# A change to a kernel

A Trainium2 kernel in raw Bass. Each change is traced through the code before it is run; then its result is given, and at the end why.

## The inputs

From the reference program:

~~~python
D_MODEL = 1024
BATCH = 1
SEQ = 1024
DEPTH = 1
HEAD_DIM = 64
FOX_HEADS = 8
FOX_WIDTH = FOX_HEADS * HEAD_DIM
MLSTM_HEADS = 8
MLSTM_QK_DIM = 32
MLSTM_V_DIM = 64
MLSTM_QK_WIDTH = MLSTM_HEADS * MLSTM_QK_DIM
MLSTM_V_WIDTH = MLSTM_HEADS * MLSTM_V_DIM
MIX_WIDTH = FOX_WIDTH + MLSTM_V_WIDTH
CONV_WIDTH = 4
FOX_BLOCK = 128
MLSTM_CHUNK = 64
SPLIT_WIDTHS = (FOX_WIDTH, FOX_WIDTH, FOX_WIDTH, FOX_HEADS,
                MLSTM_QK_WIDTH, MLSTM_QK_WIDTH, MLSTM_V_WIDTH,
                MLSTM_HEADS, MLSTM_HEADS, MLSTM_V_WIDTH)
IN_PROJ_WIDTH = sum(SPLIT_WIDTHS)
N_EXPERTS = 32
TOP_K = 4
D_EXPERT = D_MODEL
SWIGLU_ALPHA = 1.702
SWIGLU_LIMIT = 7.0
MOE_BLOCK = 128
NORM_EPS = 1e-5
kernel_name = "hymba_fox_mlstm_moe_layer"
_drawn_inputs = setup_inputs
def setup_inputs(seed: int = 0) -> dict:
    key = jax.random.key(seed)
    ks = jax.random.split(key, 20)
    n = jax.random.normal
    L = DEPTH
    return {
        "x": n(ks[0], (BATCH, SEQ, D_MODEL), jnp.float32),
        "attn_norm_w": 1.0 + 0.02 * n(ks[1], (L, D_MODEL), jnp.float32),
        "w_in": n(ks[2], (L, D_MODEL, IN_PROJ_WIDTH), jnp.float32) * D_MODEL ** -0.5,
        "fox_f_bias": 3.0 + 0.5 * n(ks[3], (L, FOX_HEADS), jnp.float32),
        "fox_q_norm_w": 1.0 + 0.02 * n(ks[4], (L, HEAD_DIM), jnp.float32),
        "fox_k_norm_w": 1.0 + 0.02 * n(ks[5], (L, HEAD_DIM), jnp.float32),
        "fox_out_norm_w": 1.0 + 0.02 * n(ks[6], (L, FOX_WIDTH), jnp.float32),
        "mlstm_conv_w": 0.5 * n(ks[7], (L, CONV_WIDTH, 2 * MLSTM_QK_WIDTH), jnp.float32),
        "mlstm_i_bias": 0.1 * n(ks[8], (L, MLSTM_HEADS), jnp.float32),
        "mlstm_f_bias": 3.0 + 0.5 * n(ks[9], (L, MLSTM_HEADS), jnp.float32),
        "mlstm_out_norm_w": 1.0 + 0.02 * n(ks[10], (L, MLSTM_V_WIDTH), jnp.float32),
        "w_out": n(ks[11], (L, MIX_WIDTH, D_MODEL), jnp.float32) * MIX_WIDTH ** -0.5,
        "moe_norm_w": 1.0 + 0.02 * n(ks[12], (L, D_MODEL), jnp.float32),
        "router_w": n(ks[13], (L, D_MODEL, N_EXPERTS), jnp.float32) * D_MODEL ** -0.5,
        "router_b": 0.01 * n(ks[14], (L, N_EXPERTS), jnp.float32),
        "expert_w_gate_up": n(ks[15], (L, N_EXPERTS, D_MODEL, 2 * D_EXPERT), jnp.float32) * D_MODEL ** -0.5,
        "expert_b_gate_up": 0.01 * n(ks[16], (L, N_EXPERTS, 2 * D_EXPERT), jnp.float32),
        "expert_w_down": n(ks[17], (L, N_EXPERTS, D_EXPERT, D_MODEL), jnp.float32) * D_EXPERT ** -0.5,
        "expert_b_down": 0.01 * n(ks[18], (L, N_EXPERTS, D_MODEL), jnp.float32),
    }
def setup_inputs(seed=0):
    import zlib
    import numpy as np
    out = dict(_drawn_inputs(seed))
    spreads = {}
    factors = {'mlstm_i_bias': 8.0, 'expert_b_gate_up': 8.0, 'expert_b_down': 8.0}
    for name, (base, spread) in spreads.items():
        noise = np.random.default_rng([zlib.crc32(name.encode()), seed]).standard_normal(out[name].shape)
        drawn = base * np.exp(spread * noise) if base else spread * noise
        out[name] = __import__('jax').numpy.asarray(drawn.astype(out[name].dtype))
    for name, factor in factors.items():
        out[name] = (out[name] * factor).astype(out[name].dtype)
    return out
~~~

## The kernel

This version passes the check below. Parts that the changes do not touch are left out, as marked.

~~~python
import math
import concourse.bass as bass
from concourse import mybir
P = 128
D = 1024
S = 1024
TT = S // P
KT = D // P
H = 8
HD = 64
QK = 32
AUG = HD + 2
SC = 2 * HD
VA = HD + 1
NE = 32
TOPK = 4
# ... lines 17 to 23 left out
NW = 3 * UN
SBMAX = S * TOPK // UN + NE
SLOTS = (SBMAX + 2) * UN
SSB = S * TOPK // NW + NE
NCH = 6
GU = 4
HC = CH // 2
C_FQ, C_FK, C_FV, C_FF, C_MQ, C_MV, C_MI, C_MF, C_MO = 0, 512, 1024, 1536, 1544, 2056, 2568, 2576, 2584
def layer_kernel(nc, A, out):
    f32, f32r, i32, u32 = mybir.dt.float32, mybir.dt.float32r, mybir.dt.int32, mybir.dt.uint32
    ALU, ACT, AX = mybir.AluOpType, mybir.ActivationFunctionType, mybir.AxisListType
    X = AX.X
    base = (nc.sbuf_base + 63) // 64 * 64
    KB = 1024
    A_X = base
    A_W = A_X + 64 * KB
    A_RAW = A_W + 64 * KB
    A_E = A_RAW + 48 * KB
    class Region:
        def __init__(self, at, size):
            self.at, self.end = at, at + size
        def take(self, name, shape, dt=f32):
            n = 4
            for d in shape[1:]:
                n *= d
            t = nc.alloc_sbuf_tensor_at(name, shape, dt, offset=self.at)
            self.at += (n + 63) // 64 * 64
            assert self.at <= self.end, name
            return t
    rx = Region(A_X, 64 * KB)
# ... lines 54 to 67 left out
    ident = ext.take("ident", [P, P])
    A_CONST = ext.at
    ones = ext.take("ones", [P, P])
    before = ext.take("before", [P, P])
# ... lines 72 to 77 left out
    A_TR = ext.at
# ... lines 79 to 105 left out
    R = r1c.take("R", [P, S])
    parts = Region(A_RAW + 44 * KB, 4 * KB).take("parts", [P, H, 2, HD], f32r)
    KRAW.append(Region(A_RAW + 44 * KB, 4 * KB).take("KRAW1", [P, H, 2, HD]))
    r3x = Region(A_X, 128 * KB)
# ... lines 110 to 139 left out
    ps = [bank_pairs[i // 2][:, (i % 2) * CH:(i % 2 + 1) * CH] for i in range(8)]
# ... lines 141 to 153 left out
    held = []
    def sem(name):
        held.append(nc.alloc_semaphore(name))
        return held[-1]
    def run(stage_):
        held.clear()
        stage_()
        nc.clear_and_free_semaphores(list(held))
        nc.all_engine_barrier(sem_only=True)
    def tok(t):
        return slice(t * P, (t + 1) * P)
    def bc(ap, shape):
        return ap.broadcast_to(shape)
# ... lines 167 to 170 left out
    def chain(eng, name):
        s, n = sem(name), [0]
        def link(ins):
            n[0] += 1
            ins.then_inc(s, 1)
            eng.wait_ge(s, n[0])
        return link
# ... lines 178 to 180 left out
    def transposes_of(pe, t, src, s_free, s_done):
        if t >= 2:
            pe.wait_ge(s_free, t - 1)
        for g in range(2):
            b = ps[2 * (t % 2) + g]
            for i in range(4):
                last = pe.transpose(b[:, i * P:(i + 1) * P], src[:, (4 * g + i) * P:(4 * g + i + 1) * P], ident[:])
# ... lines 188 to 227 left out
    def stage12():
# ... lines 229 to 234 left out
        s_whi, s_w, s_wused = sem("s1_whi"), sem("s1_w"), sem("s1_wused")
# ... lines 236 to 241 left out
        s_e, s_ln, s_tr, s_R = (sem("s1_" + n) for n in ("e", "ln", "tr", "R"))
# ... lines 243 to 245 left out
        s_qzero, s_qz, s_uz, s_sel, s_init = s2("qzero"), s2("qz"), s2("uz"), s2("sel"), s2("init")
# ... lines 247 to 261 left out
        with nc.Block() as block:
            @block.sync
            def _(sp):
# ... lines 265 to 322 left out
                def raw_rows(j):
                    if j == 0:
                        sp.wait_ge(s_w, 4 * len(KINDS))
# ... lines 326 to 356 left out
                for j in range(TT):
                    if j == 1:
                        sp.wait_ge(s_w, 4)
                        weights(1)
                    store(("mv", j))
                sp.wait_ge(s_w, 8)
                weights(2)
                for u in range(NL):
                    n, j = LATE[u]
                    if j == 1 and n + 1 < len(KINDS):
                        sp.wait_ge(s_w, 4 * (n + 1))
# ... lines 368 to 383 left out
            def _(pool):
                link = chain(pool, "s1_pool")
                pool.memset(ident[:], 0.0)
# ... lines 387 to 393 left out
                pool.affine_select(out=ident[:], in_=ident[:], compare_op=ALU.not_equal, fill=1.0,
# ... lines 395 to 425 left out
                def scale(x):
                    pool.wait_ge(s_free["dve"], FREED[OUT_OF[x]][1])
                    v = stage[:, STAGE_OF[x] % SR]
                    w = bc(qkw[:, NORMED[x] // TT, :].unsqueeze(1), [P, H, HD])
                    pool.tensor_tensor(v, v, w, ALU.mult).then_inc(s_scaled, 1)
                def weigh_keys(t):
# ... lines 432 to 436 left out
                    pool.tensor_tensor(kw[:].rearrange("p (h d) -> p h d", h=H), KTOK[:, t % 2].rearrange("p (h d) -> p h d", h=H),
                                       bc(ex[:, 1, t].unsqueeze(2), [P, H, QK]), ALU.mult).then_inc(s_kw, 1)
                def exponents(t):
                    pool.wait_ge(s_mx[t % 2], 16 * (t // 2 + 1))
                    pool.tensor_tensor(MBC[:, t % 2], bc(causalT[:].unsqueeze(1), [P, H, P]), MBC[:, t % 2], ALU.subtract).then_inc(s_Dm, 1)
                def finish(t):
# ... lines 443 to 451 left out
                    link(pool.tensor_tensor(y, y, bc(ysum[:, t % 2].unsqueeze(2), [P, H, HD]), ALU.mult))
# ... lines 453 to 475 left out
            def _(act):
                link = chain(act, "s1_act")
# ... lines 478 to 501 left out
                def spread(t):
# ... lines 503 to 506 left out
                    for h in range(H):
                        rows = slice(32 * (h % 4), 32 * (h % 4) + 32)
# ... lines 509 to 568 left out
                for b in range(2):
                    act.wait_ge(s_tr, b + 1)
                    act.activation(TR[:, 4 * b:4 * b + 4, :].rearrange("p t c -> p (t c)"), ps[b][:], ACT.Copy).then_inc(s_e, 1)
# ... lines 572 to 612 left out
            def _(dve):
                link = chain(dve, "s1_dve")
                def split_lo(n, q):
                    dve.wait_ge(s_whi, 4 * n + q + 1)
                    ks = slice(2 * q, 2 * q + 2)
                    dve.tensor_tensor(WL1[:, ks], RW[:, ks], WH1[:, ks].bitcast(f32), ALU.subtract).then_inc(s_w, 1)
# ... lines 619 to 631 left out
                def from_before(t):
# ... lines 633 to 637 left out
                    for g in range(2):
                        last = dve.tensor_tensor(tmp[:, 4 * g:4 * g + 4], ps[2 + g][:, 0:4 * VA].rearrange("p (h c) -> p h c", h=4),
                                                 bc(ex[:, 0, t, 4 * g:4 * g + 4].unsqueeze(2), [P, 4, VA]), ALU.mult)
# ... lines 641 to 649 left out
                def squares(t):
                    dve.wait_ge(s_ysq, t + 1)
                    dve.tensor_reduce(ysum[:, t % 2], ysq.rearrange("p (h c) -> p h c", h=H), X, ALU.add).then_inc(s_ysum, 1)
# ... lines 653 to 660 left out
                def state(t):
                    dve.wait_ge(s_upd, t + 1)
                    for h in range(H):
                        j, g = h % 4, h // 4
                        rows, cols = slice(32 * j, 32 * j + 32), slice(j * VA, (j + 1) * VA)
# ... lines 666 to 668 left out
                def quotient(t):
                    dve.wait_ge(s_num, t + 1)
                    d = den[:, t % 2]
                    link(dve.tensor_tensor(d.unsqueeze(2), num[:, :, HD:VA], ex[:, 3, t].unsqueeze(2), ALU.max))
                    link(dve.scalar_tensor_tensor(out=d.unsqueeze(2), in0=num[:, :, HD:VA], scalar=-1.0, in1=d.unsqueeze(2), op0=ALU.mult, op1=ALU.max))
                    link(dve.reciprocal(d, d))
                    if t == 0:
                        dve.wait_ge(s_dC, 32)
                    dve.tensor_tensor(MY[:, t].rearrange("p (h d) -> p h d", h=H), num[:, :, 0:HD], bc(d.unsqueeze(2), [P, H, HD]), ALU.mult).then_inc(s_y, 1)
# ... lines 678 to 692 left out
                def sums(x):
# ... lines 694 to 697 left out
                    dve.tensor_reduce(ssq[:, i % 2], sq[:].rearrange("p (h c) -> p h c", h=H), X, ALU.add).then_inc(s_ssq, 1)
                def normed(x):
# ... lines 700 to 702 left out
                    dve.tensor_tensor(stage[:, STAGE_OF[x] % SR], ps[4 + o % RING][:].rearrange("p (h c) -> p h c", h=H),
                                      bc(rsq[:, i % 2].unsqueeze(2), [P, H, HD]), ALU.mult).then_inc(s_free["dve"], 1)
# ... lines 705 to 710 left out
                for t in range(TT):
# ... lines 712 to 714 left out
                    if t >= 1:
                        lo_of(dve, t - 1, s_hi, s_hT, XH, XL)
                        if t <= 4:
                            split_lo(0, t - 1)
# ... lines 719 to 721 left out
                for q in range(4):
                    split_lo(1, q)
# ... lines 724 to 745 left out
                for q in range(4):
                    split_lo(2, q)
# ... lines 748 to 760 left out
                for u in range(NL):
                    n, j = LATE[u]
                    x, last = (KINDS[n], j), late(u - 1) if u >= 1 else None
                    for hf in range(2):
# ... lines 765 to 767 left out
                        if j == TT - 1 and n + 1 < len(KINDS):
                            split_lo(n + 1, 2 * hf)
                            split_lo(n + 1, 2 * hf + 1)
# ... lines 771 to 778 left out
            def _(pe):
                def group(x, between=None):
# ... lines 781 to 787 left out
                    for k in range(KT):
                        if between is not None and k % 4 == 0:
                            between(k // 4)
                        if j == 0 and k % 2 == 0:
                            pe.wait_ge(s_w, 4 * n + k // 2 + 1)
                        if kind == "qk":
                            c, cols = tok(j // 2), slice((j % 2) * CH, (j % 2 + 1) * CH)
# ... lines 795 to 803 left out
                def keys(t):
                    if t == 0:
                        pe.wait_ge(s_e, 2)
# ... lines 807 to 811 left out
                    for g in range(2):
                        last = pe.transpose(ps[2 + g][:, CH - P:CH], QKT[:, 2 + g, tok(t)], ident[:])
# ... lines 814 to 839 left out
                def piece(t, s):
                    if t is None:
                        if s == -4:
                            pe.wait_ge(s_R, 1)
                            for b in range(2):
                                for i in range(4):
                                    last = pe.transpose(ps[b][:, i * P:(i + 1) * P], R[:, tok(4 * b + i)], ident[:])
                                last.then_inc(s_tr, 1)
                        if s == -3:
                            pe.wait_ge(s_e, 2)
# ... lines 850 to 869 left out
                for g in range(2):
# ... lines 871 to 873 left out
                    cols = slice(g * CH, (g + 1) * CH)
# ... lines 875 to 879 left out
                def turn_keys(t):
                    pe.wait_ge(s_kraw[t % 2], 16 * (t // 2 + 1))
                    for g in range(2):
# ... lines 883 to 885 left out
                        for i in range(4):
                            last = pe.transpose(ps[4 + o % RING][:, i * P:(i + 1) * P], KRAW[t % 2][:, 4 * g + i].rearrange("p a d -> p (a d)"), ident[:])
# ... lines 888 to 934 left out
    for t_ in range(4):
        if t_ + 2 <= 4:
            TURNS.extend(("prep", t_ + 2, i) for i in (2, 3))
# ... lines 938 to 950 left out
    s_wr = [[nc.alloc_semaphore(f"s4_raw{c}{q}") for q in range(4)] for c in range(2)]
# ... lines 952 to 961 left out
    r4x = Region(A_X, 52 * KB)
# ... lines 963 to 967 left out
    pos = ext.take("pos", [P, TT * TOPK], u32)
    idxall = ext.take("idxall", [P, SBMAX + 3], u32)
    tab = ext.take("tab", [1, SSB + 1, 3], i32)
    nblk = ext.take("nblk", [1, 1], i32)
    expert = ext.take("expert", [P, SSB + 1])
    rowkey = ext.take("rowkey", [P, 2])
    g4 = ext.take("g4", [P, TT, TOPK])
# ... lines 975 to 982 left out
    r5 = Region(A_X + 52 * KB, 12 * KB)
    ix8 = r5.take("ix8", [P, TT, 8], u32)
    ixf = r5.take("ixf", [P, TT * TOPK])
# ... lines 986 to 994 left out
    posf = r5.take("posf", [P, TT * TOPK])
    posu = r5.take("posu", [P, TT * TOPK])
    posr = r5.take("posr", [P, TT * TOPK])
# ... lines 998 to 1002 left out
    se = r5.take("se", [P, NE])
    hot = r5.take("hot", [P, NE])
    onesE = r5.take("onesE", [P, NE])
    entf = r5.take("entf", [P, 4])
    gsum = r5.take("gsum", [P, TT])
    diag = r5.take("diag", [P, SSB + 1])
    rank = r5.take("rank", [P, TT, NE])
    braw = Region(A_X + 60 * KB, 4 * KB).take("braw", [P, 2 * CH])
    sel = Region(A_TR, 4 * KB).take("sel", [P, TT * TOPK, NE])
    r5w = Region(A_X + 64 * KB, 8 * KB)
    oneR = r5w.take("oneR", [P, 2, TOPK, UN])
    tokR = r5w.take("tokR", [P, 2, TOPK, UN], f32r)
    oneU = r5w.take("oneU", [P, 2, TOPK, NUM], f32r)
    prod = Region(A_X + 120 * KB, 4 * KB).take("prod", [P, TT * TOPK, NE])
    G = Region(A_CONST + 2 * P * 4, KB).take("G", [P, TT, NE])
    MAGIC = 12582912.0
    w_gu = A["expert_w_gate_up"][0].rearrange("e (k p) n -> e p k n", p=P)
    w_dn = A["expert_w_down"][0].rearrange("e (k p) n -> e p k n", p=P)
    b_gu, b_dn = A["expert_b_gate_up"][0], A["expert_b_down"][0]
    r6 = Region(A_X, 128 * KB)
    VH = r6.take("VH", [P, 3, KT, CH], f32r)
    A2 = r6.take("A2", [P, KT, 2 * NW], f32r)
    T2 = r6.take("T2", [P, KT, 2 * NW], f32r)
    VL = r6.take("VL", [P, 3, KT, CH], f32r)
    lo2 = r6.take("lo2", [P, CH])
    zz = r6.take("zz", [P, 2, NW])
    u1 = r6.take("u1", [P, CH])
# ... lines 1030 to 1034 left out
    btT = Region(ext.at + 16 * KB, 2 * KB).take("btT", [P, 2, 2 * GU, NE])
    r6f = Region(ext.at + 16 * KB + 2304, nc.sbuf_usable_end - ext.at - 16 * KB - 2304)
    btab = r6f.take("btab", [P, 2 * CH], f32r)
    hot_e = Region(A_CONST, KB).take("hot_e", [P, 2, P], f32r)
    r6t = Region(A_TR, 4 * KB)
    sg = r6t.take("sg", [P, GU * NW])
    icur = r6f.take("icur", [P, 3], u32)
    bcur = r6f.take("bcur", [P, 2, 2 * GU])
    ecur = r6f.take("ecur", [P, 1])
    warm = r6f.take("warm", [P, 1])
    wbT = r6f.take("wbT", [P, KT])
    HK = KT // 2
# ... lines 1047 to 1052 stand in the diff
            ks = slice(hf * HK + 2 * g, hf * HK + 2 * g + 2)
            if c < GU:
                at = (c % 2) * D + (c // 2) * CH
                src = w_gu[bass.ds(e, 1), :, ks, at:at + CH]
            else:
                src = w_dn[bass.ds(e, 1), :, ks, (c - GU) * CH:(c - GU + 1) * CH]
            sp.dma_start(RAW[:, c % 3, ks], src.rearrange("a p k n -> p (a k) n")).then_inc(s_raw[c % 3][hf], 16)
    def load(sp, c, e):
        load_half(sp, c, e, 0)
        load_half(sp, c, e, 1)
    def bias_of(c):
# ... lines 1064 to 1066 left out
    def split_hi(act, i, hf):
        ks = slice(hf * HK, (hf + 1) * HK)
        act.activation(VH[:, i, ks], RAW[:, i, ks], ACT.Copy).then_inc(s_hi, 1)
    def split_lo(dve, i, hf, rounded):
        dve.wait_ge(s_hi, rounded)
        ks = slice(hf * HK, (hf + 1) * HK)
        dve.tensor_tensor(VL[:, i, ks], RAW[:, i, ks], VH[:, i, ks].bitcast(f32), ALU.subtract).then_inc(s_w, 1)
# ... lines 1074 to 1079 left out
    HI, LO = (slice(0, P), slice(P, NW)), (slice(NW + UN, 2 * NW), slice(NW, NW + UN))
    token_bank = (pair(3, KT * P), ps[4])
    s_xT, s_xhi, s_x = (nc.alloc_semaphore("s6_" + n) for n in ("xT", "xhi", "x"))
    def tokens(pe, h):
        m = height(h)
        for k in range(KT):
            last = pe.transpose(token_bank[h][:, k * m:(k + 1) * m], xg[0:m, h, k * P:(k + 1) * P], ident[0:m, 0:m])
# ... lines 1087 to 1093 left out
    def stage3():
# ... lines 1095 to 1100 left out
        s_mx, s_nmax, s_mcol, s_S, s_P, s_pv = s3("mx"), s3("nmax"), s3("mcol"), s3("S"), s3("P"), s3("pv")
        s_whi = s3("whi")
        s_oe, s_o, s_sq, s_fsum, s_mix = s3("oe"), s3("o"), s3("sq"), s3("fsum"), s3("mix")
        def s4(n):
            return sem("s4_" + n)
        held.extend([*s_wr[0], *s_wr[1]])
        s_wb, s_rw, s_xr, s_st = s4("wb"), s4("rw"), [s4("x0"), s4("x1")], [s4("st0"), s4("st1")]
        s_sh = [s4("sh0"), s4("sh1")]
        s_whi1, s_wlo, s_pr, s_x1, s_ss, s_rs, s_h2, s_rT, s_h2T, s_l, s_lg = (s4(n) for n in ("hi", "w", "product", "x1d", "ss", "rs", "h2", "T", "h2T", "l", "lg"))
        s_M, s_mhi, s_mlo, s_rww = s4("M"), s4("mhi"), s4("mlo"), s4("rww")
# ... lines 1111 to 1116 stand in the diff
        s_wlo0 = s4("w0")
        with nc.Block() as block:
            @block.sync
            def _(sp):
                def tile(t):
                    for i, src in ((1, dQ), (0, dK)):
                        if i == 0 and t < EARLY:
                            continue
                        if i == 0 and t == EARLY:
                            sp.wait_ge(s_vt, TT)
# ... lines 1127 to 1133 left out
                for h in range(H):
                    sp.dma_start(KA[MROW:STK, h].bitcast(f32).rearrange("p (r c) -> p r c", c=P), bc(hots[MROW:STK, h].unsqueeze(1), [2 * H, TT, P])).then_inc(s_aug, 16)
# ... lines 1136 to 1142 left out
                for b in range(S * TOPK // P, SLOTS // P):
                    if b == S * TOPK // P:
                        sp.wait_ge(s_zero, 1)
                    sp.dma_start(dY[b * P:(b + 1) * P, :].rearrange("p (a c) -> p a c", a=4), bc(zeros[:].unsqueeze(1), [P, 4, 2 * P])).then_inc(s_filled, 16)
                sp.wait_ge(s_S, UNIT_OF[1, H // 2, 0])
                load_out_weights(sp)
                sp.wait_ge(s_filled, 16 * (SLOTS // P - S * TOPK // P))
# ... lines 1150 to 1158 left out
                for t in range(TT + 1):
# ... lines 1160 to 1167 left out
                    if t == TT - 1:
                        sp.wait_ge(s_M, TT)
                        load(sp, 0, 0)
                        load(sp, 1, 0)
                    if t >= 1:
                        sp.wait_ge(s_x1, 2 * t)
                        sp.dma_start(dX1[tok(t - 1), :], x1[:, (t - 1) % 2]).then_inc(s_st[(t - 1) % 2], 16)
                        sp.wait_ge(s_h2, t)
                        sp.dma_start(dH2[tok(t - 1), :], h2[:, (t - 1) % 2]).then_inc(s_sh[(t - 1) % 2], 16)
                sp.wait_ge(s_l, TT)
# ... lines 1178 to 1183 stand in the diff
            @block.gpsimd
            def _(pool):
                link = chain(pool, "s3_pool")
                pool.tensor_copy(causR[:], causal[:])
                pool.tensor_copy(identR[:], ident[:]).then_inc(s_const, 1)
                link(pool.memset(hots[:], 0.0))
                for at in (MROW, MROW + H):
                    link(pool.affine_select(out=hots[:], in_=hots[:], compare_op=ALU.not_equal, fill=1.0,
                                            base=-at, pattern=[[-1, H], [0, P]], channel_multiplier=1))
                pool.sem_inc(s_hots, 1)
# ... lines 1194 to 1206 left out
                def finish(n):
# ... lines 1208 to 1211 left out
                    link(pool.tensor_tensor(head(n), head(n), bc(fsum[:, n % 2].unsqueeze(2), [P, 4, HD]), ALU.mult))
                    pool.tensor_tensor(head(n), head(n), bc(fw[:, (n % H) * HD:(n % H + 1) * HD].unsqueeze(1), [P, 4, HD]), ALU.mult).then_inc(s_mix, 1)
# ... lines 1214 to 1249 left out
                    if t >= 2:
                        pool.wait_ge(s_sh[t % 2], 16 * (t // 2))
                    link(pool.tensor_scalar(h2[:, t % 2], x1[:, t % 2], r, None, ALU.mult))
                    pool.tensor_tensor(h2[:, t % 2], h2[:, t % 2], wb4[:], ALU.mult).then_inc(s_h2, 1)
                for i in range(2):
                    pool.wait_ge(s_st[i], 16 * HT)
                    pool.wait_ge(s_sh[i], 16 * HT)
                pool.wait_ge(s_sel, TT)
                pool.tensor_tensor(g4[:], m8[:, :, 0:TOPK], bc(m8[:, :, 0:1], [P, TT, TOPK]), ALU.subtract).then_inc(s_m, 1)
                pool.wait_ge(s_ix, 2)
# ... lines 1260 to 1265 stand in the diff
                    n = TURN_OF["prep", t, i]
                    act.wait_ge(s_T, n + 1)
                    g = i % 2
                    src = ps[6 + n % 2][:].rearrange("p (h c) -> p h c", h=4)
                    if i < 2:
                        act.activation(KB_[:, 4 * g:4 * g + 4, tok(t)], src, ACT.Copy).then_inc(s_ta, 1)
                        return
                    ins = act.activation(QB[:, t // 4, 4 * g:4 * g + 4, tok(t % 4)], src, ACT.Copy)
                    if t < 4:
                        ins = act.activation(QA[0:HD, t // 4, 4 * g:4 * g + 4, tok(t % 4)], src[HD:P], ACT.Copy)
                    ins.then_inc(s_ta, 1)
                def rows(t):
                    n = TURN_OF["rows", t]
                    act.wait_ge(s_T, n + 1)
                    act.activation(QA[CROW:STK, t // 4, :, tok(t % 4)], bc(ps[6 + n % 2][CROW:STK, 0:P].unsqueeze(1), [STK - CROW, H, P]), ACT.Copy).then_inc(s_ta, 1)
# ... lines 1281 to 1337 left out
                for t in range(TT):
# ... lines 1339 to 1343 left out
                    if t == 2:
                        act.wait_ge(s_bt, 1)
                        act.wait_ge(s_mix, NHEAD)
                        act.wait_ge(s_filled, 16 * (SLOTS // P - S * TOPK // P))
# ... lines 1348 to 1362 left out
                for q in range(2):
                    act.activation(btT[:, :, 4 * q:4 * q + 4], ps[q][:, 0:8 * NE].rearrange("p (g i e) -> p g i e", g=2, i=4), ACT.Copy).then_inc(s_btT, 1)
# ... lines 1365 to 1375 left out
                act.activation(g4[:], g4[:], ACT.Exp).then_inc(s_e, 1)
# ... lines 1377 to 1381 left out
            def _(dve):
                link = chain(dve, "s3_dve")
# ... lines 1384 to 1387 left out
                def biggest(t, h):
# ... lines 1389 to 1393 left out
                    dve.tensor_reduce(nmax[:, t % 2, h:h + 1], s_in, X, ALU.max, negate=True).then_inc(s_nmax, 1)
# ... lines 1395 to 1401 left out
                def outputs(n):
# ... lines 1403 to 1405 left out
                    link(dve.reciprocal(rl[:, n % 2], b[:, :, HD]))
                    dve.tensor_tensor(MIX[:, 4 * (n // H):4 * (n // H) + 4, (n % H) * HD:(n % H + 1) * HD], b[:, :, 0:HD],
                                      bc(rl[:, n % 2].unsqueeze(2), [P, 4, HD]), ALU.mult).then_inc(s_o, 1)
                def sums(n):
# ... lines 1410 to 1412 left out
                    dve.tensor_reduce(fsum[:, n % 2], sq4[:, n % 2], X, ALU.add).then_inc(s_fsum, 1)
# ... lines 1414 to 1440 left out
                def route(t):
# ... lines 1442 to 1447 left out
                    ks = slice(t * TOPK, (t + 1) * TOPK)
                    link(dve.tensor_copy(ixf[:, ks], ix8[:, t, 0:TOPK]))
                    link(dve.tensor_tensor(sel[:, ks], bc(iotaE[:].unsqueeze(1), [P, TOPK, NE]), bc(ixf[:, ks].unsqueeze(2), [P, TOPK, NE]), ALU.is_equal))
                    link(dve.tensor_reduce(selF[:, t], sel[:, ks].rearrange("p k e -> p e k"), X, ALU.add))
                    dve.tensor_copy(selS[:, t], selF[:, t]).then_inc(s_sel, 1)
                def residual(t, c):
# ... lines 1454 to 1461 left out
                    cols = slice(c * CH, (c + 1) * CH)
# ... lines 1463 to 1466 left out
                for q in range(4):
                    dve.wait_ge(s_whi1, q + 1)
                    ks = slice(2 * q, 2 * q + 2)
# ... lines 1470 to 1474 left out
                dve.tensor_tensor(rw[:], rw[:], bc(wbT[:].unsqueeze(2), [P, KT, NE]), ALU.mult).then_inc(s_rww, 1)
                dve.memset(onesE[:], 1.0)
                link(dve.memset(rowkey[:], -1.0))
                for g in range(4):
                    keyed = dve.tensor_scalar(rowkey[32 * g:32 * g + NE, g // 2:g // 2 + 1], srow[32 * g:32 * g + NE], -32.0 * g, None, ALU.add)
                link(keyed)
                for t in range(TT):
# ... lines 1482 to 1489 left out
                    if t in (3, 4):
                        dve.wait_ge(s_bt, 2)
                        at = 32 if t == 3 else 96
                        rows = slice(at, at + NE)
# ... lines 1494 to 1509 left out
                link(dve.scalar_tensor_tensor(out=rank[:], in0=bc(bs[:].unsqueeze(1), [P, TT, NE]), scalar=float(UN), in1=ps[6][:, 0:TT * NE].rearrange("p (t e) -> p t e", e=NE), op0=ALU.mult, op1=ALU.add))
                link(dve.tensor_tensor(prod[:].rearrange("p (t k) e -> p t k e", k=TOPK), sel[:].rearrange("p (t k) e -> p t k e", k=TOPK), bc(rank[:].unsqueeze(2), [P, TT, TOPK, NE]), ALU.mult))
                link(dve.tensor_reduce(posf[:], prod[:], X, ALU.add))
# ... lines 1513 to 1516 left out
                for t in range(TT):
                    ks = slice(t * TOPK, (t + 1) * TOPK)
                    if t >= 2:
                        dve.wait_ge(s_tok_r, t - 1)
                    dve.tensor_tensor(oneR[:, t % 2], bc(iotaR[:].unsqueeze(1), [P, TOPK, UN]), bc(posr[:, ks].unsqueeze(2), [P, TOPK, UN]), ALU.is_equal).then_inc(s_one_r, 1)
                    if t >= 2:
                        dve.wait_ge(s_list, t - 1)
                    dve.tensor_tensor(oneU[:, t % 2], bc(iotaU[:].unsqueeze(1), [P, TOPK, NUM]), bc(posu[:, ks].unsqueeze(2), [P, TOPK, NUM]), ALU.is_equal).then_inc(s_one_u, 1)
# ... lines 1525 to 1530 left out
                link(dve.tensor_reduce(entf[:, 0:1], le[:], X, ALU.add))
                link(dve.tensor_scalar(entf[:, 0:1], entf[:, 0:1], float(NE - 1), None, ALU.min))
                dve.tensor_scalar(diag[:], ident[:, 0:SSB + 1], entf[:, 0:1], None, ALU.mult).then_inc(s_diag, 1)
                link(dve.tensor_scalar(hot[:], iotaE[:], entf[:, 0:1], None, ALU.is_equal))
                link(dve.tensor_tensor(ns[:], ns[:], se[:], ALU.subtract))
                link(dve.scalar_tensor_tensor(out=ns[:], in0=ns[:], scalar=3.0, in1=bs[:], op0=ALU.mult, op1=ALU.add))
                link(dve.scalar_tensor_tensor(out=ns[:], in0=srow[:, 0:1].broadcast_to([P, NE]), scalar=3.0, in1=ns[:], op0=ALU.mult, op1=ALU.add))
                link(dve.tensor_tensor(ns[:], ns[:], hot[:], ALU.mult))
                link(dve.tensor_reduce(entf[:, 1:2], ns[:], X, ALU.add))
                link(dve.tensor_tensor(hot[:], be[:], hot[:], ALU.mult))
                link(dve.tensor_reduce(entf[:, 3:4], hot[:], X, ALU.add))
                link(dve.tensor_tensor(entf[:, 2:3], entf[:, 3:4], entf[:, 1:2], ALU.subtract))
                link(dve.tensor_scalar(entf[:, 2:3], entf[:, 2:3], 2.5, None, ALU.is_gt))
                dve.tensor_scalar(entf[:, 1:2], entf[:, 1:2], float(SBMAX - 1), None, ALU.min).then_inc(s_tab, 1)
# ... lines 1545 to 1561 stand in the diff
            def _(pe):
                def free_turn(n):
                    if n >= 2:
                        x = TURNS[n - 2]
                        if x in BY_ACT:
                            pe.wait_ge(s_ta, BY_ACT[x] + 1)
                        else:
                            pe.wait_ge(s_o, x[1] + 1)
                def prepare(t, i):
                    n = TURN_OF["prep", t, i]
                    if t >= 3:
                        pe.wait_ge(s_ld[i // 2][t % 2], 16 * ((t - (3 if i >= 2 else EARLY)) // 2 + 1))
                    free_turn(n)
                    for h in range(4):
                        raw = qks[t % 2][:, i // 2] if t >= 3 else QRAW[:, t]
                        src = raw[:, 4 * (i % 2) + h].rearrange("p a d -> p (a d)")
                        last = pe.transpose(ps[6 + n % 2][:, h * P:(h + 1) * P], src, ident[:])
# ... lines 1579 to 1600 left out
                def rows(t):
# ... lines 1602 to 1604 left out
                    pe.transpose(ps[6 + n % 2][0:STK, 0:P], mcol[:, t % 2].bitcast(f32), ident[:]).then_inc(s_T, 1)
# ... lines 1606 to 1632 left out
                def turn_out(n):
# ... lines 1634 to 1636 left out
                    for t in range(4):
                        last = pe.transpose(ps[6 + k % 2][:, t * VA:(t + 1) * VA], OE[0:VA, n % 2, tok(t)], ident[0:VA, 0:VA])
# ... lines 1639 to 1666 left out
                def mixed(t):
# ... lines 1668 to 1675 left out
                    for k in range(KT):
                        src = MIX[:, t, k * P:(k + 1) * P] if k < 4 else MY[:, t, (k - 4) * P:(k - 3) * P]
                        last = pe.transpose((ps[2 + k // 4] if t == 0 else ps[6 + k // 4])[:, (k % 4) * P:(k % 4 + 1) * P], src, ident[:])
# ... lines 1679 to 1685 left out
                def later_tiles(t):
# ... lines 1687 to 1689 left out
                    pe.matmul(o, onesR[:], bc(selS[:, t:t + 1], [P, n, NE]), start=t == 0, stop=False)
                def turn(t, g):
# ... lines 1692 to 1694 left out
                    for i in range(4):
                        k = 4 * g + i
                        last = pe.transpose(ps[4 + g][:, i * P:(i + 1) * P], x1[:, t % 2, k * P:(k + 1) * P], ident[:])
# ... lines 1698 to 1726 left out
                for g in range(2):
                    for i in range(2 * GU):
                        a, j = i // 4, i % 4
                        rows, at = slice(64 * a, 64 * a + NE), g * CH + j * P
                        last = pe.transpose(ps[a][:, (4 * g + i % 4) * NE:(4 * g + i % 4 + 1) * NE], braw[rows, at:at + P], ident[rows, rows])
# ... lines 1732 to 1738 left out
                pe.matmul(ps[6][:, (TT - 1) * NE:TT * NE], beforeR[:], selS[:, TT - 1], start=False, stop=True).then_inc(s_rank, 1)
                for t in range(TT):
                    pe.wait_ge(s_tok_r, t + 1)
                    pe.wait_ge(s_one_u, t + 1)
                    for k in range(TOPK):
                        last = pe.matmul(ps[7][0:UN, 0:NUM], tokR[:, t % 2, k], oneU[:, t % 2, k], start=t == 0 and k == 0, stop=t == TT - 1 and k == TOPK - 1)
                    last.then_inc(s_list, 1)
                pe.wait_ge(s_diag, 1)
                pe.matmul(ps[2][:, 0:SSB + 1], ones[:], diag[:], start=True, stop=True).then_inc(s_exp, 1)
                pe.wait_ge(s_tab, 1)
# ... lines 1749 to 1758 stand in the diff
    acc = r7.take("acc", [P, TT, D])
    G3 = r7.take("G3", [P, TT, 3 * NE], f32r)
    GT = r7.take("GT", [P, S], f32r)
    bdr = r7.take("bdr", [P, D])
    bd3 = r7.take("bd3", [P, D], f32r)
    gdiag = r7.take("gdiag", [P, TT, P])
    def stage6():
        def s6(n):
            return sem("s6_" + n)
        s_mm, s_ea, s_up = s6("mm"), s6("evict_act"), s6("up")
        s_waited = s6("waited")
# ... lines 1770 to 1776 stand in the diff
        G2, N2, GN, N4 = 2 * GU, 2 * NCH, 4 * GU, 4 * NCH
        def s7(n):
            return sem("s7_" + n)
        s_x1, s_picked, s_sum, s_sent = [s7("x0"), s7("x1")], [[s7(f"y{i}{k}") for k in range(TOPK)] for i in range(YR)], s7("acc"), s7("out")
        s_gd = s7("gates_diagonal")
        s_bd, s_bhi, s_blo, s_g3, s_gT, s_gt, s_yb, s_xb = s7("bias"), s7("bias_hi"), s7("bias_lo"), s7("gates3"), s7("gates_turned"), s7("gates_kept"), s7("y_bias"), s7("x_bias")
        HI_ALL, LEFT = slice(0, NW), slice(P, 2 * P)
        yfold = lo2[0:UN]
        def pick(n):
            return n // 8, n % 8 // 4, n % 4
        def superblocks(eng, narrow, wide):
            n = eng.value_load(nblk[0:1, 0:1], min_val=1, max_val=SSB)
            with eng.Fori(0, SSB) as s:
# ... lines 1790 to 1798 left out
        with nc.Block() as block:
            @block.sync
            def _(sp):
# ... lines 1802 to 1809 left out
                def narrow(s):
                    e, en, fb = begin(s)
                    for c in range(NCH):
                        wait(s_w, s * N2 + (2 * (c + 2) + 2))
                        load_half(sp, (c + 5) % NCH, e if c == 0 else en, 1)
# ... lines 1815 to 1819 left out
                        wait(s_w, s * N2 + (2 * (c + 3) + 1))
                        load_half(sp, c, en, 0)
                def wide(s):
                    e, en, fb = begin(s)
                    for c in range(NCH):
                        wait(s_w, s * N2 + (2 * (c + 2) + 2))
                        load_half(sp, (c + 5) % NCH, e if c == 0 else en, 1)
                        if c >= GU:
                            for h in range(2):
                                if h == 0:
                                    wait(s_ea, s * N4 + (4 * c + 10))
                                else:
                                    wait(s_yl, s * 2 + (c - GU + 3))
                                sp.dma_start(dY[bass.ds(fb * UN + h * P, height(h)), (c - GU) * CH:(c - GU + 1) * CH], (yb[:, c % 2], yl[0:UN, c % 2])[h]).then_inc(s_st[c % 2], 16)
# ... lines 1834 to 1840 stand in the diff
                for j in range(2):
                    sp.dma_start(dY[0:P, j * CH:(j + 1) * CH], yb[:, j]).then_inc(s_st[j], 16)
                n = superblocks(sp, narrow, wide)
                for t in range(TT):
                    sp.wait_ge(s_xb, t + 1)
                    sp.dma_start(out2[tok(t), :], acc[:, t]).then_inc(s_sent, 16)
                sp.wait_ge(s_sent, 16 * TT)
                for i in range(3):
                    for hf in range(2):
                        wait(s_raw[i][hf], n * 64 + (64 if i < 2 or hf == 0 else 32))
            @block.gpsimd
            def _(pool):
# ... lines 1853 to 1855 left out
                def biases(at, e, count):
                    pool.tensor_copy(bcur[:], btT[:, :, :, bass.ds(e, 1)].rearrange("p g i a -> p g (i a)")).then_inc(s_bcur, 1)
                    pool.tensor_copy(ecur[:], expert[:, at]).then_inc(s_ecur, 1)
                    wait(s_ecur, count)
                    pool.tensor_scalar(hot_e[:], bc(rowkey[:].unsqueeze(2), [P, 2, P]), ecur[:, 0:1], None, ALU.is_equal).then_inc(s_hot, 1)
# ... lines 1861 to 1869 left out
                def narrow(s):
                    en = begin(s)
                    wait(s_bu, s + 1)
                    biases(bass.ds(s + 1, 1), en, s + 2)
                def wide(s):
                    en = begin(s)
                    for i in range(G2):
                        at = (i % 2) * HC
                        wait(s_up, s * GN + (8 * (i // 4) + 4 + i % 4 + 1))
                        wait(s_a, s * G2 + (2 + max(0, i - 1)))
# ... lines 1880 to 1886 stand in the diff
                def residual(t):
                    pool.dma_start(acc[:, t], dX1[tok(t), :]).then_inc(s_x1[t % 2], 16)
                wait(s_hi, n * N2 + 6)
                wait(s_w, n * N2 + 5)
                for g in range(3):
                    pool.dma_start(bdr[NE * g:NE * g + NE], b_dn).then_inc(s_bd, 16)
                residual(0)
                residual(1)
                for i in range(2):
                    wait(s_st[i], n * 32 + 16)
                for t in range(TT):
                    if t >= YR:
                        pool.wait_ge(s_sum, (TOPK - 1) * (t - YR + 1))
                        pool.wait_ge(s_yb, t - YR + 1)
                    for k in range(TOPK):
                        pool.indirect_dma_start(yk[:, t % YR, k], None, dY, bass.IndirectOffsetOnAxis(ap=pos[:, t * TOPK + k:t * TOPK + k + 1], axis=0)).then_inc(s_picked[t % YR][k], 16)
# ... lines 1903 to 1906 left out
            def _(act):
# ... lines 1908 to 1952 left out
                def wide(s):
                    begin(s)
                    act.wait_ge(s_bcur, s + 1)
                    act.wait_ge(s_yl, s * 2 + 2)
                    for n in range(GN):
# ... lines 1958 to 1962 left out
                        act.activation(lo2[:, at:at + NW], ps[n % 4][:, NW:2 * NW], ACT.Identity, bias=bcur[:, g, i:i + 1]).then_inc(s_ea, 1)
# ... lines 1964 to 1983 left out
                act.wait_ge(s_w, n * N2 + 5)
                for t in range(TT):
                    act.activation(gdiag[:, t], ident[:], ACT.Copy, scale=g4[:, t, 0:1]).then_inc(s_gd, 1)
# ... lines 1987 to 1991 left out
            def _(dve):
# ... lines 1993 to 2002 left out
                def second_half(s, c):
                    split_lo(dve, (c + 2) % 3, 1, s * N2 + (2 * (c + 2) + 2))
                def first_half(s, c):
                    split_lo(dve, c % 3, 0, s * N2 + (2 * (c + 3) + 1))
# ... lines 2007 to 2048 left out
                    second_half(s, GU - 1)
                    first_half(s, GU - 1)
                    for c in range(GU, NCH):
                        tokens_lo(dve, c - GU, s * 2 + (c - GU + 3))
                        second_half(s, c)
                        dve.wait_ge(s_ea, s * N4 + (4 * c + 12))
                        dve.wait_ge(s_st[c % 2], s * 32 + 16)
                        dve.tensor_tensor(yl[0:UN, c % 2], ps[2 * (c % 2) + 1][0:UN], yfold, ALU.add).then_inc(s_yl, 1)
                        first_half(s, c)
                dve.sem_inc(s_a, 2)
# ... lines 2059 to 2068 stand in the diff
                dve.wait_ge(s_g3, 1)
                dve.tensor_copy(G3[:, :, 2 * NE:3 * NE], G3[:, :, 0:NE].bitcast(f32)).then_inc(s_g3, 1)
                dve.tensor_tensor(G3[:, :, NE:2 * NE], G[:], G3[:, :, 0:NE].bitcast(f32), ALU.subtract).then_inc(s_g3, 1)
                dve.wait_ge(s_bhi, 1)
                low = slice(2 * NE, 3 * NE)
                dve.tensor_tensor(bd3[low], bdr[low], bd3[low].bitcast(f32), ALU.subtract).then_inc(s_blo, 1)
                for t in range(TT):
                    dve.wait_ge(s_x1[t % 2], 16 * (t // 2 + 1))
                    for k in range(1, TOPK):
                        dve.wait_ge(s_picked[t % YR][k], 16 * (t // YR + 1))
                        dve.scalar_tensor_tensor(out=acc[:, t], in0=yk[:, t % YR, k], scalar=g4[:, t, k:k + 1], in1=acc[:, t],
                                                 op0=ALU.mult, op1=ALU.add).then_inc(s_sum, 1)
                        dve.wait_ge(s_sum, (TOPK - 1) * t + k)
# ... lines 2082 to 2084 left out
            def _(pe):
# ... lines 2086 to 2090 left out
                def product(s, o, c, left, ks):
                    for k in ks:
                        if k % HK == 0:
                            pe.wait_ge(s_w, s * N2 + (2 * c + 1 + k // HK))
# ... lines 2095 to 2101 left out
                def bias_in(o, c):
                    return pe.matmul(o, hot_e[:, c // 2], btab[:, (c % 2) * CH:(c % 2 + 1) * CH], start=True, stop=False)
                def turned(s, a):
                    pe.wait_ge(s_a, s * G2 + (2 + (a + 1) * 4))
                    pe.wait_ge(s_act, s * G2 + (2 + a * 4))
                    for j in range(4):
                        last = pe.transpose(ps[4 + a][:, j * P:(j + 1) * P], qa[:, j * P:(j + 1) * P], ident[:])
                    last.then_inc(s_aT, 4)
                def begin(s):
                    pe.wait_ge(s_x, s * 2 + 2)
                    pe.wait_ge(s_hot, s + 1)
                def narrow(s):
                    begin(s)
                    for c in range(NCH):
# ... lines 2116 to 2121 left out
                        if c < GU:
                            biased = bias_in(o, c)
                            if c == GU - 1:
                                biased.then_inc(s_bu, 1)
# ... lines 2126 to 2138 left out
                def wide(s):
                    begin(s)
                    for n in range(GN):
# ... lines 2142 to 2148 left out
                        for k in range(KT):
                            if j == 0 and k % HK == 0:
                                pe.wait_ge(s_w, s * N2 + (2 * c + 1 + k // HK))
                            col = slice(j * P, (j + 1) * P)
# ... lines 2153 to 2157 left out
                        if n == GN - 1:
                            used.then_inc(s_bu, 1)
# ... lines 2160 to 2178 left out
                for t in range(TT):
                    last = pe.transpose(pair(3, S)[0:3 * NE, tok(t)], G3[:, t].bitcast(f32), ident[:])
# ... lines 2181 to 2213 left out
~~~

## The check

Each version is built for the chip and then run in the instruction-level simulator with its race detector on. The run must end, and the outputs must be finite and agree with the reference within bounds. A version can fail by a data race, a semaphore race, a deadlock, NaN or inf, wrong values, a read of memory that it has not written, or a refusal by the build. The simulator fills memory that was never written with NaN and refuses most reads of bytes that still belong to an earlier tile. The race detector takes semaphore waits and drains, with what follows from them, as order. Queue order serves between TensorE's matmuls and transposes, except in the row-tile case below; on another engine it does not order a compute instruction's write after an earlier compute instruction's read, whatever the distance. It also counts as data races, when nothing orders them, two engines on one PSUM bank and 32-partition quadrant, reads included; two matmuls from different row tiles of one tiling mode into one bank and quadrant; and two Pool instructions in which different Q7 cores both read or both write the same 16 partitions, the cores being counted from each operand's start partition. A wait on an engine's compute instruction covers its earlier compute instructions. Most reads of SBUF or PSUM bytes last written under another tensor's name are refused, padding included.

## Change 1, to the kernel above

~~~diff
--- before.py
+++ after.py
@@ -1047,6 +1047,7 @@
     TOP = ALPHA * LIMIT / (1.0 + math.exp(-ALPHA * LIMIT))
     s_raw = [[nc.alloc_semaphore(f"s6_raw{i}{hf}") for hf in range(2)] for i in range(3)]
     s_hi, s_w = nc.alloc_semaphore("s6_hi"), nc.alloc_semaphore("s6_w")
+    s_ecur, s_hot, s_bcur = (nc.alloc_semaphore("s6_" + n) for n in ("expert_now", "hot", "bias_now"))
     s_ic, s_xg = nc.alloc_semaphore("s6_ic"), [nc.alloc_semaphore(f"s6_xg{h}") for h in range(2)]
     def load_half(sp, c, e, hf):
         for g in range(2):
@@ -1111,6 +1112,7 @@
         def s5(n):
             return sem("s5_" + n)
         s_it, s_on, s_sel, s_rank, s_one_r, s_tok_r, s_one_u, s_list, s_e = (s5(n) for n in ("iota", "ones", "sel", "rank", "one_r", "tok_r", "one_u", "list", "exp"))
+        s_blocks = s5("block_experts")
         s_m, s_tab, s_tb, s_ix, s_ixz = s5("m"), s5("tabs"), s5("tab_rows"), s5("idx"), s5("idx_zero")
         s_braw, s_diag, s_exp, s_bt, s_bT, s_btT = s5("braw"), s5("diag"), s5("expert"), s5("btable"), s5("bturned"), s5("btT")
         HT = TT // 2
@@ -1178,6 +1180,8 @@
                 load(sp, 2, 0)
                 sp.wait_ge(s_w, 2)
                 load(sp, 3, 0)
+                sp.wait_ge(s_w, 3)
+                load_half(sp, 4, 0, 0)
                 for i in range(2):
                     sp.wait_ge(s_st[i], 16 * HT)
                     sp.wait_ge(s_sh[i], 16 * HT)
@@ -1260,6 +1264,12 @@
                 pool.tensor_copy(icur[:], idxall[:, 0:3]).then_inc(s_ic, 1)
                 pool.wait_ge(s_ic, 1)
                 gather(pool)
+                pool.wait_ge(s_btT, 2)
+                pool.tensor_copy(bcur[:], btT[:, :, :, 0:1].rearrange("p g i a -> p g (i a)")).then_inc(s_bcur, 1)
+                pool.wait_ge(s_blocks, 1)
+                pool.tensor_copy(ecur[:], expert[:, 0:1]).then_inc(s_ecur, 1)
+                pool.wait_ge(s_ecur, 1)
+                pool.tensor_scalar(hot_e[:], bc(rowkey[:].unsqueeze(2), [P, 2, P]), ecur[:, 0:1], None, ALU.is_equal).then_inc(s_hot, 1)
             @block.scalar
             def _(act):
                 def prepared(t, i):
@@ -1545,17 +1555,12 @@
                 dve.tensor_copy(nblk[:], se[0:1, NE - 1:NE])
                 dve.tensor_copy(pos[:], posf[:])
                 dve.wait_ge(s_exp, 1)
-                dve.tensor_copy(expert[:], ps[2][:, 0:SSB + 1])
+                dve.tensor_copy(expert[:], ps[2][:, 0:SSB + 1]).then_inc(s_blocks, 1)
                 dve.wait_ge(s_tb, 1)
                 dve.tensor_copy(tab[:].rearrange("a s j -> a j s"), ps[3][0:1, 0:3 * UN].rearrange("a (j s) -> a j s", j=3)[:, :, 0:SSB + 1])
                 split_lo(dve, 0, 0, 1)
                 split_lo(dve, 0, 1, 2)
-                dve.wait_ge(s_e, 1)
-                link(dve.tensor_reduce(gsum[:], g4[:], X, ALU.add))
-                link(dve.reciprocal(gsum[:], gsum[:]))
-                link(dve.tensor_tensor(g4[:], g4[:], bc(gsum[:].unsqueeze(2), [P, TT, TOPK]), ALU.mult))
-                link(dve.tensor_tensor(prod[:], sel[:], bc(g4[:].rearrange("p t k -> p (t k)").unsqueeze(2), [P, TT * TOPK, NE]), ALU.mult))
-                dve.tensor_reduce(G[:], prod[:].rearrange("p (t k) e -> p t e k", k=TOPK), X, ALU.add)
+                split_lo(dve, 1, 0, 3)
                 for h in range(2):
                     tokens_lo(dve, h, h + 1)
             @block.tensor
@@ -1749,10 +1754,15 @@
                 for j in range(3):
                     last = pe.matmul(ps[3][0:1, j * UN:j * UN + SSB + 1], entf[:, j:j + 1], ident[:, 0:SSB + 1], start=True, stop=True)
                 last.then_inc(s_tb, 1)
+                def long_products(n):
+                    for i in range(n):
+                        pe.matmul(ps[5][:].rearrange("p (a c) -> p a c", a=4), ident[:], bc(ident[:].unsqueeze(1), [P, 4, P]), start=True, stop=True)
+                long_products(3)
                 pe.wait_ge(s_ix, 2)
                 for h in range(2):
                     pe.wait_ge(s_xg[h], 16)
                     tokens(pe, h)
+                long_products(5)
     YR = 4
     r7 = Region(A_X, 128 * KB)
     yk = r7.take("yk", [P, YR, TOPK, D])
@@ -1770,7 +1780,8 @@
         held.extend([s_xT, s_xhi, s_x])
         s_a, s_aT, s_ahi, s_act = s6("a"), s6("aT"), s6("ahi"), s6("act")
         s_sg, s_clip = s6("sg"), s6("clip")
-        s_ecur, s_hot, s_bcur, s_bu = s6("expert_now"), s6("hot"), s6("bias_now"), s6("bias_used")
+        s_bu = s6("bias_used")
+        held.extend([s_ecur, s_hot, s_bcur])
         s_st, s_y0, s_warm = [s6("st0"), s6("st1")], s6("y0"), s6("warm")
         held.extend([*s_raw[0], *s_raw[1], *s_raw[2], s_hi, s_w, s_ic, *s_xg])
         s_yl = s6("left_rows")
@@ -1834,7 +1845,7 @@
                         wait(s_w, s * N2 + (2 * (c + 3) + 1))
                         load_half(sp, c, en, 0)
                 sp.wait_ge(s_w, 4)
-                load(sp, 4, 0)
+                load_half(sp, 4, 0, 1)
                 sp.wait_ge(s_w, 5)
                 load_half(sp, 5, 0, 0)
                 sp.wait_ge(s_y0, 1)
@@ -1880,7 +1891,6 @@
                         pool.tensor_scalar(u1[:, at:at + NW], zz[:, i % 2], LIMIT + 1.0, 1.0 - LIMIT, ALU.min, ALU.max).then_inc(s_clip, 1)
                     wait(s_bu, s + 1)
                     biases(bass.ds(s + 1, 1), en, s + 2)
-                biases(slice(0, 1), 0, 1)
                 n = superblocks(pool, narrow, wide)
                 wait(s_xg[0], n * 16 + 16)
                 wait(s_xg[1], n * 16 + 16)
@@ -2059,10 +2069,15 @@
                 dve.sem_inc(s_ea, 8)
                 dve.sem_inc(s_act, 2)
                 dve.sem_inc(s_yl, 2)
-                split_lo(dve, 1, 0, 3)
                 split_lo(dve, 1, 1, 4)
                 split_lo(dve, 2, 0, 5)
                 dve.memset(yb[:], 0.0).then_inc(s_y0, 1)
+                link = chain(dve, "s6_dve")
+                link(dve.tensor_reduce(gsum[:], g4[:], X, ALU.add))
+                link(dve.reciprocal(gsum[:], gsum[:]))
+                link(dve.tensor_tensor(g4[:], g4[:], bc(gsum[:].unsqueeze(2), [P, TT, TOPK]), ALU.mult))
+                link(dve.tensor_tensor(prod[:], sel[:], bc(g4[:].rearrange("p t k -> p (t k)").unsqueeze(2), [P, TT * TOPK, NE]), ALU.mult))
+                dve.tensor_reduce(G[:], prod[:].rearrange("p (t k) e -> p t e k", k=TOPK), X, ALU.add)
                 n = superblocks(dve, narrow, wide)
                 dve.wait_ge(s_w, n * N2 + 5)
                 dve.tensor_copy(G3[:, :, 0:NE], G[:]).then_inc(s_g3, 1)
~~~

### Trace

1. Inventory, in diff order.
- `s_ecur, s_hot, s_bcur` are allocated beside `s_hi, s_w`, outside any stage.
- `s_blocks` is a new stage-3 semaphore.
- SP gains `sp.wait_ge(s_w, 3)` and `load_half(sp, 4, 0, 0)`, which touch RAW slot 1, k 0 to 3, and `s_raw[1][0]`.
- Pool gains the writes of `bcur`, `ecur` and `hot_e` in stage 3.
- DVE increments `s_blocks` at the `expert` copy, loses the wait on `s_e` and the g4/prod/G block, and gains `split_lo(dve, 1, 0, 3)`.
- PE gains 3 and 5 long products into `ps[5]`.
- Stage 6: `held` takes the three semaphores, SP loads only half 1 of chunk 4, and Pool drops its first `biases`.
- Stage 6 DVE drops one split and takes the g4/prod/G block, on chain `s6_dve`, just before `superblocks`.

2. Semaphores for the first expert. Is every count kept? Formerly `biases(slice(0, 1), 0, 1)` gave one increment each to `s_bcur`, `s_ecur` and `s_hot`. The stage-3 lines give the same single increments, and `pool.wait_ge(s_ecur, 1)` stands between. Stage 3's `held` does not list the three, so its clearing leaves them at 1. Stage 6 then waits for `s_bcur >= s + 1` and `s_hot >= s + 1`, which is 1 at s=0. The next `biases` passes `s + 2`, which is 2. The counts agree.

3. Can Pool's new waits form a cycle? Pool waits on `s_btT` 2 (ACT's two evictions) and then on `s_blocks` 1. DVE raises `s_blocks` after `s_exp`, PE raises that after `s_diag`, and DVE raises `s_diag` earlier in its own stream. Pool has already issued `gather`. None of those printed producers waits on the new Pool instructions, so this printed chain has no cycle.

4. `hot_e` lies at A_CONST for 1 KiB: 2 x 128 x 4 bytes, over `ones` (512 bytes) and `before` (512 bytes). Does the early write hit a live reader? The printed reader of `ones` is `pe.matmul(ps[2][:, 0:SSB + 1], ones[:], diag[:])`. Its `s_exp` is waited on by DVE before `s_blocks`, and Pool waits for that. The later rank product uses `beforeR`, not `before`. `rowkey` is written by DVE before the `expert` copy, so `s_blocks` covers it too. That order holds.

5. RAW slot 1. `load_half(sp, 4, 0, 0)` overwrites chunk 1, half 0. `s_w` 3 is `split_lo(dve, 1, 0, 3)`, which read that half after ACT's third rounding. SP may therefore overwrite it. Stage 6 loads half 1 after `s_w` 4, so chunk 4 is loaded exactly once. Whether ACT makes the third rounding within stage 3 is in omitted lines 1348 to 1362. VL slot 1 half 0, at A_X + 88 to 96 KiB, may have earlier tenants in omitted allocations. Neither supports a finding.

6. Long products. `[P, 4, P]` is 512 fp32 columns, one bank, with fp32 stationary and moving operands in SBUF. Token transposes use banks 6, 7 and 4, not 5. Bank 5's earlier printed writer is the x1 turn `ps[4 + g]`; its evictions lie in omitted lines. The later printed PE writer of the bank is `turned`, with a=1, and PE queue order serves between those writes. The Trainium skill (PSUM) says that a bank is shared per quadrant between engines, but no printed other engine reads bank 5 at that point. Nothing is seen here.

7. The removed `dve.wait_ge(s_e, 1)`: is g4's Exp ordered before the moved read? The stage boundary comes between. `nblk`, `tab` and `pos` already have DVE writes without an increment and are read in stage 6 by other engines, so the passing version relies on the boundary for completed engine work. No fault is drawn from this wait alone.

8. Where do the moved buffers lie? UN follows from HI and LO: `slice(0, P)` pairs with `slice(NW + UN, 2 * NW)`, whose width is 2 UN, so UN = 64 and NW = 192. CH = 512 and KT = 8. In `r6`, from A_X:
- VH is 3 x 8 x 512 x 4 = 48 KiB, at 0 to 48.
- A2 is 8 x 384 x 4 = 12 KiB, at 48 to 60.
- T2 is 12 KiB, at 60 to 72.
- VL is 48 KiB, at 72 to 120.
- `lo2` is 2 KiB, at 120 to 122.
- `zz` is 2 x 192 x 4 = 1536 bytes, at 122 to 123.5.
- `u1` is 2 KiB, from 123.5.

`prod` is `Region(A_X + 120 * KB, 4 * KB)`, so it spans 120 to 124 KiB. It covers all of `lo2` and `zz` and the first 512 bytes of `u1`. `sel` is at A_TR, under `sg` (4 x 192 x 4 = 3072 bytes). `gsum` is in `r5`, inside A_X + 52 to 64 KiB, beside A2 and T2. Formerly these were finished before the stage boundary. Now they are alive in stage 6 with the new tenants.

9. Does anything hold ACT off `lo2` until DVE has finished `prod`? In stage 6 DVE issues `dve.sem_inc(s_a, 2)`, `s_ea` 8, `s_act` 2 and `s_yl` 2 first. Then come `split_lo(dve, 1, 1, 4)`, `split_lo(dve, 2, 0, 5)`, the `yb` memset, and only then gsum, reciprocal, g4, prod and G. The links raise a private chain on which only DVE waits. The write and read at issue are `dve.tensor_tensor(prod[:], ...)` and `dve.tensor_reduce(G[:], prod...)`; the second carries no increment.

10. ACT by hand, a wide superblock at s=0. `act.wait_ge(s_bcur, 1)` is met from stage 3. `act.wait_ge(s_yl, s * 2 + 2)` asks for 2, met by the credit issued before the block. Then n=0 writes `lo2[:, at:at + NW]` from `ps[0][:, NW:2 * NW]`, which needs PE's group 0.

PE needs `s_x` 2 and `s_hot` 1 (both from stage 3) and `s_w` 1 and 2, from `split_lo(0, 0)` and `(0, 1)`, also stage 3. A bank-free wait, if any, is served by the `s_ea` or the `s_yl` credit. None of these comes after the `prod` instructions in DVE's queue.

11. Could omitted lines 1958 to 1962 add a DVE wait? `s_up` has no credit, since Pool's count for i=0 is 8*0 + 4 + 0 + 1 = 5, the fifth group. For n=0 it stands at 0 and can only rise after DVE consumes group 0. A wait for it before group 0's eviction would hang. The diff adds no semaphore carrying `prod`'s completion to another engine. So ACT's first `lo2` write and DVE's write and read of the same 2 KiB are unordered.

12. Middle and last trips. At n=4, groups whose eviction follows an `s_up` increment are ordered, since DVE raised it after the moved block. At i=0 Pool's `u1` write waits for `s_up` 5, hence after `prod`. The unsafe window is therefore the first groups of the first superblock. If that one is narrow, its buffers are in omitted lines; `sg` over `sel` is then the place in doubt. Whether the first is wide depends on expert 0 filling three blocks, so more than 128 rows out of a mean of 128.

13. The other moved operands. `gsum` meets A2, whose first printed prerequisite is `turned` on `s_a` 6; DVE's credit is only 2, so superblock work lies between. G, at A_CONST + 1 KiB, lies just beyond `hot_e` and stays clear of it.

14. Weighing. The early `hot_e`, the early load and the long products hold as far as printed. The first fault to be met is `lo2` against `prod`: the vector engine's late normalisation shares bytes with a buffer that ACT may fill as soon as PE's first group ends. The forecast is a data race; the remaining doubt is whether the first superblock is wide, and the omitted ACT lines.

Verdict before the run: it fails with a data race (chance of passing: 22 in 100).

### Result

The version failed with a data race.

~~~text
RaceCondition: Single-core race (core 0)
WRITE(prod_184) without proper synchronization with prior op WRITE(lo2_190) which is Activation instruction #493, but this WRITE is only synchronized with Activation instructions through #490.
Prior Instruction I-8141 : ACT Activation wait:S[s6_mm]>=R[Activation_tmp_8138] out=[dt.float32@lo2_190_set:[[512, 128], [1, 192]]] in=[dt.float32@banks0_1_set+192:[[1024, 128], [1, 192]], dt.float32@bcur_202_set:[[16, 128], [1, 1]], 1, 0] func=ActivationFunctionType.Identity  update:S[s6_evict_act]++1
Current Instruction I-8505 : DVE TensorTensor wait:S[s6_dve]>=3 out=[dt.float32@prod_184_set:[[1024, 128], [1, 1024]]] in=[dt.float32@sel_180_set:[[1024, 128], [1, 1024]], dt.float32@g4_147_set:[[32, 128], [1, 32], [0, 32]]] op=AluOpType.mult  update:S[s6_dve]++1
~~~

## Trying a fix

Steps 8 to 10 found this fault: DVE's I-8505 writes `prod_184` over `lo2_190`, which ACT's I-8141 (#493) wrote; DVE is ordered only through #490. One completion signal must hold first-use writers of lo2 and sg, and DVE's own overwrites, behind the G reduction.

~~~diff
--- before.py
+++ after.py
@@ -1781,5 +1781,5 @@
         s_a, s_aT, s_ahi, s_act = s6("a"), s6("aT"), s6("ahi"), s6("act")
         s_sg, s_clip = s6("sg"), s6("clip")
-        s_bu = s6("bias_used")
+        s_bu, s_gnorm = s6("bias_used"), s6("gates_normal")
         held.extend([s_ecur, s_hot, s_bcur])
         s_st, s_y0, s_warm = [s6("st0"), s6("st1")], s6("y0"), s6("warm")
@@ -1963,4 +1963,5 @@
                 def wide(s):
                     begin(s)
+                    act.wait_ge(s_gnorm, 1)
                     act.wait_ge(s_bcur, s + 1)
                     act.wait_ge(s_yl, s * 2 + 2)
@@ -2078,5 +2079,6 @@
                 link(dve.tensor_tensor(g4[:], g4[:], bc(gsum[:].unsqueeze(2), [P, TT, TOPK]), ALU.mult))
                 link(dve.tensor_tensor(prod[:], sel[:], bc(g4[:].rearrange("p t k -> p (t k)").unsqueeze(2), [P, TT * TOPK, NE]), ALU.mult))
-                dve.tensor_reduce(G[:], prod[:].rearrange("p (t k) e -> p t e k", k=TOPK), X, ALU.add)
+                dve.tensor_reduce(G[:], prod[:].rearrange("p (t k) e -> p t e k", k=TOPK), X, ALU.add).then_inc(s_gnorm, 1)
+                dve.wait_ge(s_gnorm, 1)
                 n = superblocks(dve, narrow, wide)
                 dve.wait_ge(s_w, n * N2 + 5)
@@ -2128,4 +2130,5 @@
                 def narrow(s):
                     begin(s)
+                    pe.wait_ge(s_gnorm, 1)
                     for c in range(NCH):
                         if c == NCH - 1:
~~~

ACT's wide path cannot write lo2 or sg before G is reduced; the narrow path is held through PE, and DVE waits before reusing prod's bytes. The new waits could deadlock if ACT's fifth rounding came inside the loop, but Pool's final count of `n * N2 + 6` implies that six roundings precede it. The left-out offset of gsum, which must miss T2, and other unprinted writers remain the main risk. Chance of passing: 82 in 100.

The patched version passed the check.

The run confirms that the simulator accepts the three waits; it was not run on a chip. The patch cures the race, at the price of overlap: ACT's wide evictions, and on the narrow path PE's products, wait for G. The narrow hold was not tested alone. Six roundings before the loop and narrow's coverage through PE are inferences about left-out ACT lines. Moving `prod` alone would leave `sel` under `sg`.

## Why change 1 failed

Accesses by two engines to the same bytes, at least one of them a write, need a chain of waits or drains between them, and credits issued before the moved block give none; this follows from the check's rule that waits and drains make order. Before the change, stage 3's end separated them.

The result on a chip could be wrong: the overview page of the Trainium skill calls unsynchronised concurrent access to one memory a real hazard. Biased results in `lo2` could be overwritten before use (not run).

The trace in hindsight. The forecast was right. Steps 8 to 11 decided it: the byte ranges, and no wait of ACT on the moved block.

Step 4 has one slip: it calls the rank product later, but PE issues that product before the `ones` product. Its conclusion does not depend on that.

Step 11 guessed about the left-out ACT lines and about who raises `s_up`. Step 12 left open whether the first superblock is wide; the message's operands make that likely. Step 13's ordering of `gsum` against A2 rests on left-out lines too, as does step 5's third rounding.

The pass of the patched version settles, for the simulator, the early `hot_e`, the early load, the long products and the dropped `s_e` wait of step 7. The place that step 12 doubts, `sg` over `sel`, is held by the same waits as far as the printed lines show.

To carry over. When work is moved past a stage barrier in a kernel with hand-placed SBUF addresses, add up the byte range of each scratch tensor it uses against the later stage's tensors, and check that every access to the shared bytes that must come after the moved work is ordered after it by waits or drains; semaphores raised before the moved work, credits among them, give no such order.
